# A change to a kernel

A Trainium2 kernel in raw Bass. Each change is traced through the code before it is run; then its result is given, and at the end why.

## The inputs

From the reference program:

~~~python
D_MODEL = 1024
BATCH = 1
SEQ = 256
DEPTH = 1
DEC_BATCH = 8
DEC_SEQ = 8
PAST_LEN = 2048
PAGE_SIZE = 128
D_MIX = D_MODEL
CONV_W = D_MIX // 2
CONV_GROUPS = 8
CONV_K = 3
LRU_W = D_MIX - CONV_W
LRU_HEADS = 8
LRU_HEAD_DIM = LRU_W // LRU_HEADS
LRU_CONV_K = 4
LRU_C = 8.0
N_EXPERTS = 32
TOP_K = 4
D_FF = D_MODEL
SWIGLU_LIMIT = 7.0
SWIGLU_ALPHA = 1.702
MOE_BLOCK = 128
LN_EPS = 1e-5
RMS_EPS = 1e-6
DEEPNORM_ALPHA = (2.0 * DEPTH) ** 0.25
DEEPNORM_BETA = (8.0 * DEPTH) ** -0.25
IN_COLS = 3 * CONV_W + 2 * LRU_W
kernel_name = "hybrid_conv_rglru_moe_decoder_step"
~~~

The reference program's inputs, by name, type and shape:

~~~text
x_prompt: float32 [1, 256, 1024]
x_sample: float32 [8, 8, 1024]
state_conv_a: float32 [1, 8, 2, 512]
state_conv_b: float32 [1, 8, 3, 512]
state_lru_h: float32 [1, 8, 512]
w_in: float32 [1, 1024, 2560]
conv_a_w: float32 [1, 3, 512]
conv_b_w: float32 [1, 4, 512]
conv_b_b: float32 [1, 512]
lru_wa: float32 [1, 8, 64, 64]
lru_ba: float32 [1, 512]
lru_wi: float32 [1, 8, 64, 64]
lru_bi: float32 [1, 512]
lru_lambda: float32 [1, 512]
gn_a: float32 [1, 512]
gn_b: float32 [1, 512]
w_out: float32 [1, 1024, 1024]
ln1_g: float32 [1, 1024]
ln1_b: float32 [1, 1024]
router_w: float32 [1, 1024, 32]
router_b: float32 [1, 32]
exp_w_gate: float32 [1, 32, 1024, 1024]
exp_b_gate: float32 [1, 32, 1024]
exp_w_up: float32 [1, 32, 1024, 1024]
exp_b_up: float32 [1, 32, 1024]
exp_w_down: float32 [1, 32, 1024, 1024]
exp_b_down: float32 [1, 32, 1024]
ln2_g: float32 [1, 1024]
ln2_b: float32 [1, 1024]
~~~

## The kernel

This version passes the check below. Parts that the changes do not touch are left out, as marked.

~~~python
import itertools
import math
from contextlib import ExitStack
import concourse.bass as bass
from concourse import mybir
P = 128
D = 1024
CH = D // P
SEQ = 256
NB, DS = 8, 8
T = SEQ + NB * DS
TILES = [(0, 128), (128, 128), (256, 64)]
# ... lines 13 to 19 left out
NE, TOPK = 32, 4
UT = 64
MAXU = NE + T * TOPK // UT
TABW = MAXU + 2
HALF = D // 2
SLOTW = 4 * D
NSLOT = 6
ALPHA = 2.0 ** 0.25
# ... lines 28 to 34 stand in the diff
ROW_SA, ROW_SB, ROW_H0, ROW_LG, ROW_LB, ROWS = 13, 29, 53, 61, 63, 65
CHAN = 68
# ... lines 37 to 45 left out
NORM_ORDER = (0, 2, 1)
GI = 4 + 128
BIAS_AFTER = 20
# ... lines 49 to 55 stand in the diff
    ALU, ACT, AX = mybir.AluOpType, mybir.ActivationFunctionType, mybir.AxisListType
    with ExitStack() as ctx:
        def sb(name, shape, dt=fp32):
            return ctx.enter_context(nc.sbuf_tensor(name, shape, dt))
        def sem(name):
            return ctx.enter_context(nc.semaphore(name))
# ... lines 62 to 64 left out
        ln_g = late_pad[:, 3 * D:4 * D]
        xT = sb("xT", [P, CH, T])
        ident = sb("ident", [P, P])
        ones = sb("ones", [P, P])
        ones_bf = sb("ones_bf", [P, P], bf16)
# ... lines 70 to 83 left out
        unit_steps = sb("unit_steps", [P, T // UT - 1])
# ... lines 85 to 88 left out
        ln_b = sb("ln_b", [P, D])
        stats = sb("stats", [P, 3, 12])
        mean_var = sb("mean_var", [P, 3, 2])
        rstd = sb("rstd", [P, 3])
        shift = sb("shift", [P, 3])
        unit_expert = sb("unit_expert", [1, TABW], i32)
        units_through = sb("units_through", [1, NE], i32)
# ... lines 96 to 99 left out
        def carve(parts, *dims):
            n = math.prod(dims)
            v = area[0:parts, at[0]:at[0] + n]
            at[0] += n
            assert at[0] <= AREA, at[0]
            return v if len(dims) == 1 else v.rearrange("p (a b) -> p a b", b=dims[1])
# ... lines 106 to 110 left out
        mult = carve(P, CT, OW)
# ... lines 112 to 131 left out
        unit_area = sb("unit_area", [P, 4 * HALF])
# ... lines 133 to 135 left out
        down_bias = ln_b[:, 0:HALF]
# ... lines 137 to 141 left out
        top_v = carve(P, 3, 8)
# ... lines 143 to 156 left out
        pos = carve(P, 3, NE)
        first_member = carve(P, 3, UT)
        ended = carve(P, NE)
# ... lines 160 to 165 stand in the diff
        rests = [unit_area[:, 0:D], unit_area[:, D:2 * D]]
        xT_flat = xT[:, :, :].rearrange("p c t -> p (c t)")
        mixT_flat = mixT[:, :, :].rearrange("p c t -> p (c t)")
        x_parts = [xT_flat[:, k * HALF:(k + 1) * HALF].bitcast(bf16) for k in range(5)] + \
            [mixT_flat[:, k * HALF:(k + 1) * HALF].bitcast(bf16) for k in range(3)]
        x_rows = mixT_flat[:, 3 * HALF:4 * HALF]
        xTu = mixT_flat[:, 4 * HALF:5 * HALF]
# ... lines 173 to 178 stand in the diff
        bank = [ctx.enter_context(nc.psum_tensor(f"bank{i}", [P, 512], fp32)) for i in range(8)]
        S = {n: sem(n) for n in (
            "params_in gatew_in router_in ln1_in ln2_in "
            "ident_ok four_ok consts_ok pads_ok input_bias_ok hist_ok "
            "xt_psum xt_dve xt_act chan_psum chan_ok lam_dve lam_act lam_ok "
            "proj_done xl_ok gl_ok c_ok bank_dve plain_ok xc_ok gates_psum sig_ok gelu_in gelu_t ath_ok one_m mult_ok "
# ... lines 185 to 192 stand in the diff
            "member_ok slots_ok gathered rows_ok xu_psum xu_ok hu_psum hu_ok y_done y_ok "
            "gate_slot_ok y_hi_ok y_rest_ok y_mid_ok gate_ident_ok gated_ok spread_psum spread_ok seeded combined "
# ... lines 195 to 201 stand in the diff
        half_used = [sem(f"half_used{m}") for m in range(3)]
        product_done = ["gate_done", "up_done", "y_done"]
# ... lines 204 to 206 left out
        experts = [a["exp_w_gate"][0], a["exp_w_up"][0], a["exp_w_down"][0]]
        biases = [a["exp_b_gate"][0], a["exp_b_up"][0], a["exp_b_down"][0]]
        def slot_src(s, e):
            m = experts[s // 2]
            rows = m[e, (s % 2) * HALF:(s % 2 + 1) * HALF, :] if isinstance(e, int) else \
# ... lines 212 to 217 left out
        def logits(t):
            return bank[LOGIT_BANKS[t]][:, 0:NE + 8 - TOPK]
        def sum_bank(t, h_):
            b = bank[SUM_BANKS[t][h_]]
            return b[:, :] if t < 2 else b[UT * h_:UT * h_ + UT, :]
# ... lines 223 to 226 left out
        def _(sp):
# ... lines 228 to 246 left out
            for i in range(3):
                for m in range(2):
                    sp.dma_start(bias_raw[i * NE:(i + 1) * NE, m, :], biases[m]).then_inc(S["bias_in"], 16)
            for s in range(3):
                sp.dma_start(ring[:, s, :], slot_src(s, 0)).then_inc(slot_loaded[s], 16)
            sp.dma_start(router_w[:, :, :], a["router_w"][0].rearrange("(c p) e -> p c e", p=P))\
# ... lines 253 to 258 stand in the diff
            for i, (g, s) in enumerate(IN_GROUPS[3:]):
# ... lines 260 to 269 left out
            sp.wait_ge(S["states_ok"], 1)
# ... lines 271 to 277 left out
            sp.wait_ge(S["states_sb"], 1)
            for name, col, n in (("prompt_conv_a", OUT_PA, 2), ("prompt_conv_b", OUT_PB, 3),
# ... lines 280 to 282 left out
                dst = a[name][0]
# ... lines 284 to 295 stand in the diff
                else:
                    sp.wait_ge(slot_loaded[0], e * 16 + 16)
# ... lines 298 to 305 stand in the diff
                for _, c, end in pieces:
                    i = FIRST_PIECES.index((s, c, end))
                    sp.wait_ge(S["chunks_used"], used * len(FIRST_PIECES) + i)
                    sp.sem_inc(S["sp_step"], 1)
                    sp.dma_start(ring[:, s, c * D:end * D], slot_src(s, 1)[:, c * D:end * D])\
                        .then_inc(first_pieces_in[s], 16)
# ... lines 312 to 323 stand in the diff
            with sp.Fori(3, LOOP_END, len(pads)) as e:
                for k in range(len(pads)):
                    expert = sp.value_load(expert_at[0:1, bass.ds(e + k, 1)], min_val=0, max_val=NE - 1)
# ... lines 327 to 332 left out
            for e, s in itertools.product((NE - 2, NE - 1), range(NSLOT)):
                if s == 0:
                    used = sp.value_load(units_through[0:1, e - 1:e], min_val=1, max_val=MAXU)
                sp.wait_ge(freed[s], used)
# ... lines 337 to 355 left out
            for t, (t0, n) in enumerate(TILES):
                for h_ in range(2):
                    cols = slice(h_ * HALF, (h_ + 1) * HALF)
# ... lines 359 to 366 left out
        def _(pool):
            g = nc.gpsimd
            step = [0]
            def settle(ins):
                step[0] += 1
                ins.then_inc(S["pool_step"], 1)
                pool.wait_ge(S["pool_step"], step[0])
# ... lines 374 to 427 left out
            put(OUT_PA, 2, cv_pad[:, :, S0 - 2:S0])
# ... lines 429 to 447 stand in the diff
                used = pool.value_load(units_through[0:1, before], min_val=1, max_val=MAXU)
                freed = (half_used[0], S["gate_done"], half_used[1], S["up_done"], half_used[2], S["y_done"])
                for s in slots:
                    pool.wait_ge(pad_loaded[s], (e - (s < DIRECT)) * 16)
                    pool.wait_ge(freed[s], used)
                    pool.sem_inc(S["pool_step"], 1)
                    if s > slots[0] or s == 0:
                        before_it = (s - 1) % NSLOT
                        pool.wait_ge(slot_loaded[before_it], (e - (s == 0)) * 16 + 16 * (PRIOR[before_it] + 1))
# ... lines 457 to 459 left out
                    g.tensor_copy(ring[:, s, 3 * D:], src(s)[:, 3 * D:]).then_inc(slot_loaded[s], 16)
# ... lines 461 to 468 left out
            for t in range(2):
                for h_ in range(2):
                    cols = slice(h_ * HALF, (h_ + 1) * HALF)
# ... lines 472 to 475 left out
        def _(act):
            s_ = nc.scalar
            step = [0]
            def settle(ins):
                step[0] += 1
                ins.then_inc(S["act_step"], 1)
                act.wait_ge(S["act_step"], step[0])
# ... lines 483 to 558 left out
            def states_copied():
                act.wait_ge(S["states_psum"], 1)
                s_.copy(states_out, bank[2][0:OUTS, :]).then_inc(S["states_sb"], 1)
            def x1t(t, h_, count):
                act.wait_ge(S["x1t_psum"], count)
                s_.copy(xT[:, 4 * h_:4 * h_ + 4, t * P:(t + 1) * P],
                        bank[((2, 3), (4, 5))[t][h_]][:, :].rearrange("p (c n) -> p c n", c=4))\
                    .then_inc(S["x1t_act"], 1)
            def logit_parts(t):
                n = TILES[t][1]
                act.wait_ge(S["part_psum"], NORM_ORDER.index(t) + 1)
                s_.copy(logit_part[:, t, 0:n], bank[LOGIT_BANKS[t]][:, 0:n]).then_inc(S["part_ok"], 1)
            def root(t):
                n = TILES[t][1]
                act.wait_ge(S["var_ok"], NORM_ORDER.index(t) + 1)
                s_.activation(rstd[0:n, t:t + 1], rstd[0:n, t:t + 1], ACT.Sqrt).then_inc(S["rstd_ok"], 1)
            def normed(t, cols):
                n = TILES[t][1]
                act.wait_ge(S["shift_ok"], NORM_ORDER.index(t) + 1)
                s_.activation(x[0:n, t, cols], x[0:n, t, cols], ACT.Identity, bias=shift[0:n, t:t + 1],
                              scale=rstd[0:n, t:t + 1]).then_inc(S["norm_ok"], 1)
# ... lines 580 to 582 left out
            x1t(0, 1, 1)
# ... lines 584 to 589 stand in the diff
            root(1)
# ... lines 591 to 612 stand in the diff
                act.wait_ge(S["rest_ok"], t + 1)
                s_.copy(x_parts[3 * t + 1], rests[t]).then_inc(S["mid_ok"], 1)
# ... lines 615 to 624 stand in the diff
                t = g // 2
                if t == 0:
# ... lines 627 to 633 stand in the diff
                s_.activation(sig, bank[0][:, :], ACT.Sigmoid, scale=SWISH).then_inc(S["sig_done"], 1)
                if more_to_come:
                    act.wait_ge(S["gathered"], u + 2)
                    s_.copy(x_rows, bank[3][:, :]).then_inc(S["rows_ok"], 1)
                if not more_to_come:
                    for half, b in enumerate((3, 0)):
                        cols = slice(half * 2 * P, (half + 1) * 2 * P)
                        act.wait_ge(S["hu_psum"], u + 1 + half)
                        s_.copy(hTu[:, cols], bank[b][:, cols]).then_inc(S["hu_ok"], 1)
                else:
# ... lines 644 to 651 stand in the diff
                act.wait_ge(S["y_done"], u + 1)
                act.wait_ge(S["gate_slot_ok"], u + 1)
                if not more_to_come:
                    for q in range(2):
                        cols = slice(q * 2 * P, (q + 1) * 2 * P)
                        s_.mul(y_last[:, cols], bank[1][:, cols], gate_slot[:, 0:1]).then_inc(S["y_ok"], 1)
                    return
                s_.mul(y_parts[0], bank[1][:, :], gate_slot[:, 0:1]).then_inc(S["y_hi_ok"], 1)
                act.wait_ge(S["y_rest_ok"], u + 1)
                s_.copy(y_parts[1], bank[1][:, :]).then_inc(S["y_mid_ok"], 1)
# ... lines 662 to 664 left out
            for t in range(2):
                act.wait_ge(S["ln2_var"], t + 1)
                s_.activation(rstd[:, t:t + 1], rstd[:, t:t + 1], ACT.Sqrt).then_inc(S["ln2_rstd"], 1)
                act.wait_ge(S["ln2_rstd"], t + 1)
                for h_ in range(2):
                    cols = slice(h_ * HALF, (h_ + 1) * HALF)
# ... lines 671 to 676 left out
        def _(dve):
            v = nc.vector
            step = [0]
            def settle(ins):
                step[0] += 1
                ins.then_inc(S["dve_step"], 1)
                dve.wait_ge(S["dve_step"], step[0])
# ... lines 684 to 734 left out
            dve.wait_ge(S["bias_in"], 96)
# ... lines 736 to 738 left out
            v.tensor_tensor(bias_parts[0:NE], bias_raw[0:NE], bias_parts[0:NE], ALU.subtract)\
                .then_inc(S["bias_split"], 1)
            v.tensor_copy(bias_sel[:, :], four_ident[0:3 * NE, 0:1].to_broadcast([3 * NE, UT])).then_inc(S["sel_ok"], 1)
            arg = tmp[:, :, 0:T]
            dve.wait_ge(S["gl_ok"], CT)
# ... lines 744 to 750 stand in the diff
                    last = v.tensor_tensor(dst[:, part, :], router_w[:, part, :],
# ... lines 752 to 854 left out
            def inverse_variance(t, n, s):
                settle(v.bn_aggr(mean_var[0:n, t, :], stats[0:n, t, :].rearrange("p (a b) -> p a b", b=6)))
                settle(v.tensor_scalar(rstd[0:n, t:t + 1], mean_var[0:n, t, 1:2], LN_EPS, None, ALU.add))
                v.reciprocal(rstd[0:n, t:t + 1], rstd[0:n, t:t + 1]).then_inc(S[s], 1)
            def base_logits(t):
                n, i = TILES[t][1], NORM_ORDER.index(t)
                dve.wait_ge(S["rstd_ok"], i + 1)
                v.tensor_scalar(shift[0:n, t:t + 1], mean_var[0:n, t, 0:1], rstd[0:n, t:t + 1], -1.0,
                                ALU.mult, ALU.mult).then_inc(S["shift_ok"], 1)
# ... lines 864 to 875 stand in the diff
                dve.wait_ge(S["lru_left"], 3)
# ... lines 877 to 879 left out
            def half_residual(t, h_, done):
                cols = slice(h_ * HALF, (h_ + 1) * HALF)
                dve.wait_ge(S["out_psum"], done)
                v.scalar_tensor_tensor(x[:, t, cols], bank[CONV_BANKS[t][h_]][:, :], rms[:, 3 + t:4 + t], x[:, t, cols],
# ... lines 884 to 898 stand in the diff
                    .then_inc(S["chosen_ok"], 1)
                v.tensor_scalar(gsum[:, t:t + 1], top_v[:, t, 0:1], -1.0, None, ALU.mult).then_inc(S["top_ok"], 1)
            residual(0)
            settle(v.memset(ends[:, 0:1], 0.0))
            residual(2)
# ... lines 904 to 932 stand in the diff
                dve.wait_ge(S["slots_ok"], done)
                v.tensor_tensor(member[:, :, :], iota_s[:, :].unsqueeze(1).to_broadcast([P, 3, UT]),
                                slot_in_unit[:, :].unsqueeze(2).to_broadcast([P, 3, UT]), ALU.is_equal)\
                    .then_inc(S["member_ok"], 1)
            dve.wait_ge(S["rank_psum"], 4)
# ... lines 938 to 947 left out
            v.reduce_sum(expert_col, ended, AX.X).then_inc(S["expert_col_ok"], 1)
# ... lines 949 to 963 left out
            def gated_members(src, e):
                v.tensor_copy(scatter[:, :, :].rearrange("p t (h s) -> p t h s", h=2),
                              src[:, :, :].unsqueeze(2).to_broadcast([P, 3, 2, UT]))
# ... lines 967 to 973 stand in the diff
            settle(v.reduce_sum(gsum[:, 3:6], gate_of, AX.X))
# ... lines 975 to 978 left out
            settle(v.tensor_tensor(gate_rest, gate_of, gate_parts[:, :, :, 0], ALU.subtract))
            settle(v.tensor_copy(gate_parts[:, :, :, 1], gate_rest))
# ... lines 981 to 988 stand in the diff
                v.tensor_tensor(rests[t], x[:, t, :], x_parts[3 * t], ALU.subtract).then_inc(S["rest_ok"], 1)
            dve.wait_ge(S["rest_ok"], 2)
            dve.wait_ge(S["mid_ok"], 1)
            v.tensor_tensor(x_parts[2], rests[0], x_parts[1], ALU.subtract).then_inc(S["parts_ok"], 1)
            dve.wait_ge(S["parts_ok"], 1)
# ... lines 994 to 999 stand in the diff
            dve.wait_ge(S["rest_ok"], 3)
# ... lines 1001 to 1010 stand in the diff
                v.tensor_scalar(bank[0][:, :], bank[0][:, :], LIMIT, None, ALU.min).then_inc(S["gate_free"], 1)
# ... lines 1012 to 1017 left out
                dve.wait_ge(S["up_done"], u + 1)
                if not then:
                    dve.wait_ge(S["glu_ok"], u + 1)
                    for half in range(2):
# ... lines 1022 to 1024 left out
                        dve.wait_ge(S["up_free"], u + 1 + half)
# ... lines 1026 to 1080 left out
        def _(pe):
# ... lines 1082 to 1203 left out
            def router(t, chunks, copied):
                t0, n = TILES[t]
# ... lines 1206 to 1216 left out
            def stay_warm(n, b=6):
                for _ in range(n):
                    mm(bank[b][:, 0:CH * NE], ident[:, :], router_w[:, :, :].rearrange("p c e -> p (c e)"),
                       start=True, stop=True)
# ... lines 1221 to 1227 left out
            router(0, whole, 2).then_inc(S["part_psum"], 1)
            x1t(1, upper, 4)
            logit_sum(0)
            router(2, whole, 3).then_inc(S["part_psum"], 1)
            router(1, lower, 4)
            router(1, upper, 5).then_inc(S["part_psum"], 1)
            logit_sum(2)
            logit_sum(1)
            states_rows()
# ... lines 1237 to 1270 stand in the diff
            members_of(rank_of[1], 0, every, True)
            members_of(rank_of[1], 2, every, False)
            rank_in_tile(rank_of[1], 1, every, False)
            for t, (t0, n) in enumerate(TILES):
# ... lines 1275 to 1282 stand in the diff
                        last = mm(bank[3][side * UT:(side + 1) * UT, :], member[:, k // 3, :],
                                  x_parts[k][:, side * HALF:(side + 1) * HALF], start=k == 0, stop=k == 7,
                                  skip_group_check=True)
                last.then_inc(S["gathered"], 1)
            def transposed(b, src, s):
                for c in range(4):
                    last = nc.tensor.transpose(bank[b][:, c * P:(c + 1) * P],
                                               src.rearrange("p (k c) -> p c k", c=4)[:, c, :], ident[:, :])
# ... lines 1291 to 1317 stand in the diff
                        pe.wait_ge(slot_loaded[2 * m + hf], e * 16 + 16 * (PRIOR[2 * m + hf] + 1))
                    w = slot(2 * m + hf)
                    for c in range(4):
                        if pieces and m == 2 and (hf, c) == (0, 2):
# ... lines 1322 to 1327 stand in the diff
                            last = mm(bank[b][side * UT:(side + 1) * UT, :], lhsT,
                                      w[:, c, side * HALF:(side + 1) * HALF],
# ... lines 1330 to 1335 stand in the diff
                            between()
                last.then_inc(S[s], 1)
            def biased(b, m):
                for side in range(2):
                    last = mm(bank[b][side * UT:(side + 1) * UT, :], bias_sel[:, :],
# ... lines 1341 to 1347 stand in the diff
                    mm(sum_bank(t, h_), gates_T[rows, cols], down_bias[rows, :],
                       start=False, stop=False, skip_group_check=True)
            def combine(u):
                pe.wait_ge(S["spread_ok"], u + 1)
                pe.wait_ge(S["y_ok"], u + 1)
                for t, (t0, n) in enumerate(TILES):
                    for k in range(3):
                        for h_ in range(2):
                            rows = slice(UT * h_, UT * h_ + UT)
                            mm(sum_bank(t, h_), spread[rows, t, 4:4 + n], y_parts[k][rows, :],
                               start=False, stop=False, skip_group_check=True)
            def last_combine():
                pe.wait_ge(S["spread_ok"], n_last + 1)
                stay_warm(1, 0)
                for t, (t0, n) in enumerate(TILES):
                    for q in range(2):
                        if t == 0:
                            pe.wait_ge(S["y_ok"], n_last + 1 + q)
                        cols = slice(q * 2 * P, (q + 1) * 2 * P)
                        for h_ in range(2):
                            rows = slice(UT * h_, UT * h_ + UT)
# ... lines 1369 to 1381 stand in the diff
                    pe.wait_ge(S["low_zero"], 1)
                    pe.wait_ge(S["member_ok"], u + 4)
                    gather()
                def members_spread(b):
                    pe.wait_ge(S["glu_ok"], u + 1)
                    pe.wait_ge(S["gated_ok"], u + 1)
                    for t, (t0, n) in enumerate(TILES):
                        last = mm(bank[b][:, t * GI:t * GI + 4 + n], scatter[0:n, t, :],
                                  gate_and_ident[0:n, t, 0:4 + n], start=True, stop=True)
                    last.then_inc(S["spread_psum"], 1)
                if not more_to_come:
                    stay_warm(2, 3)
                    for half, b in enumerate((3, 0)):
                        pe.wait_ge(S["hid_ok"], u + 1 + half)
                        for c in (2 * half, 2 * half + 1):
                            last = nc.tensor.transpose(bank[b][:, c * P:(c + 1) * P],
                                                       hid.rearrange("p (k c) -> p c k", c=4)[:, c, :], ident[:, :])
                        last.then_inc(S["hu_psum"], 1)
                    pe.wait_ge(S["hu_ok"], u + 1)
                    product(1, 2, hTu, "y_done", e, between=lambda: members_spread(3), pieces=True)
                    return
                pe.wait_ge(S["hid_ok"], u + 1)
                transposed(1, hid, "hu_psum")
                pe.wait_ge(S["rows_ok"], u + 2)
                transposed(3, x_rows, "xu_psum")
                members_spread(0)
                pe.wait_ge(S["hu_ok"], u + 1)
                product(1, 2, hTu, "y_done", e)
            def later_units(first, end):
                with pe.Fori(first, end) as before:
# ... lines 1412 to 1418 stand in the diff
            gated_biases()
# ... lines 1420 to 1446 left out
~~~

## The check

Each version is built for the chip and then run in the instruction-level simulator with its race detector on. The run must end, and the outputs must be finite and agree with the reference within bounds. A version can fail by a data race, a semaphore race, a deadlock, NaN or inf, wrong values, a read of memory that it has not written, or a refusal by the build. The simulator fills memory that was never written with NaN and refuses most reads of bytes that still belong to an earlier tile.

## Change 1, to the kernel above

~~~diff
--- before.py
+++ after.py
@@ -28,7 +28,6 @@
 LIMIT, SWISH = 7.0, 1.702
 LN_EPS, RMS_EPS = 1e-5, 1e-6
 BELOW, TAKEN = -3e38, 3e38
-X1_SHARES = (1, 2, 1)
 LRU_C = 8.0
 GELU_A, GELU_B = 0.044715, math.sqrt(2.0 / math.pi)
 ROW_WA, ROW_WB, ROW_CB, ROW_BA, ROW_BI, ROW_LAM, ROW_GA, ROW_GB = 0, 3, 7, 8, 9, 10, 11, 12
@@ -49,7 +48,8 @@
 EARLY, LATE, LATER_BY = slice(2, 10), slice(10, 18), 8
 LOOP_END = 28
 DIRECT = 2
-FIRST_PIECES = [(0, 0, 1), (0, 1, 2), (1, 0, 2)]
+FIRST_PIECES = [(s, c, c + 1) for s in range(2) for c in range(3)]
+FIRST_T_BANKS = (5, 2)
 def hybrid_layer(nc, a):
     fp32, bf16 = mybir.dt.float32, mybir.dt.bfloat16
     i32, u32 = mybir.dt.int32, mybir.dt.uint32
@@ -160,6 +160,9 @@
         expert_col = carve(P, 1)
         first_place = carve(P, 3)
         gate_rest = carve(P, 3, NE)
+        first_steps = carve(1, T // UT - 1)
+        first_more = carve(1, 1)
+        down_raw = unit_area[:, 3 * HALF - HALF // 2:4 * HALF - HALF // 2]
         hTu, hid, sig, y_most = (unit_area[:, i * HALF:(i + 1) * HALF] for i in range(4))
         spread_last, y_last = y_most[:, 0:3 * GI - UT], sig
         y_parts = [y_most.bitcast(bf16)[:, 0:HALF], y_most.bitcast(bf16)[:, HALF:], y_least]
@@ -173,6 +176,9 @@
         states_out = mixT_flat[0:OUTS, 0:CW]
         bias_raw = mixT_flat[0:3 * NE, 0:2 * D].rearrange("p (m n) -> p m n", m=2)
         chosen = sb("chosen", [P, 3, NE], bf16)
+        first_chosen = sb("first_chosen", [P, 4], bf16)
+        norm_cols = sb("norm_cols", [P, 2, 8])
+        first_units = sb("first_units", [1, 1], i32)
         expert_at = sb("expert_at", [1, NE], i32)
         gate_part = sb("gate_part", [P, 3])
         slot_in_unit = sb("slot_in_unit", [P, 3])
@@ -185,8 +191,8 @@
             "x_scaled h_ok sqb_ok rmsb_psum rmsb_in rmsb_ok yb_ok conv_ok gained_ok squared sqa_ok rmsa_psum rmsa_in rmsa_ok "
             "cv_ok states_ok states_psum states_sb states_dma "
             "lru_psum lru_left out_psum resid_ok chunks_used var_ok rstd_ok shift_ok norm_ok "
-            "x1t_psum x1t_act part_psum part_ok logit_psum top_ok exp_ok chosen_ok rank_psum "
-            "expert_col_ok expert_psum tab_ok bias_in bias_split gu_bias_used down_bias_in gates_T_psum gates_T_ok "
+            "x1t_psum x1t_act part_psum part_ok logit_psum top_ok exp_ok chosen_ok first_chosen_ok rank_psum "
+            "expert_col_ok expert_psum tab_ok bias_in bias_split gu_bias_used down_bias_in down_ready gates_T_psum gates_T_ok "
             "hi_ok rest_ok mid_ok low_zero parts_ok "
             "sel_ok "
             "gate_done gate_free up_done up_free sig_done glu_ok hid_ok banks_open "
@@ -195,7 +201,7 @@
             "ln2_centred ln2_var ln2_rstd ln2_scaled out_dma dve_step act_step pool_step sp_step").split()}
         slot_loaded = [sem(f"slot_loaded{i}") for i in range(NSLOT)]
         pad_loaded = [sem(f"pad_loaded{i}") for i in range(NSLOT)]
-        x_in, x1_ok, ln2_ok = ([sem(f"{n}{t}") for t in range(3)] for n in ("x_in", "x1_ok", "ln2_ok"))
+        x_in, ln2_ok = ([sem(f"{n}{t}") for t in range(3)] for n in ("x_in", "ln2_ok"))
         arrived = [sem(f"arrived{c}") for c in range(CH)]
         piece_in = {3: {0: arrived[0], 3: arrived[1]}, 5: {0: arrived[2], 3: arrived[3]}}
         first_pieces_in = [arrived[4], arrived[5]]
@@ -253,6 +259,13 @@
                 .then_inc(S["router_in"], 16)
             sp.dma_start(router_b[:, :], a["router_b"].partition_broadcast(P).rearrange("p o n -> p (o n)"))\
                 .then_inc(S["router_in"], 16)
+            for i, name in enumerate(("ln1_g", "ln1_b")):
+                sp.dma_start(norm_cols[:, i, :].rearrange("p (s c) -> p s c", c=4),
+                             a[name][0].rearrange("(s p c) -> p s c", s=2, c=4)).then_inc(S["router_in"], 16)
+            for g in range(4):
+                h_ = g % 2
+                sp.dma_start(down_raw[g * NE:(g + 1) * NE, :], a["exp_b_down"][0][:, h_ * HALF:(h_ + 1) * HALF])\
+                    .then_inc(S["down_bias_in"], 16)
             for v, name in ((ln_g, "ln1_g"), (ln_b, "ln1_b")):
                 sp.dma_start(v[:, :], a[name].partition_broadcast(P).rearrange("p o n -> p (o n)"))\
                     .then_inc(S["ln1_in"], 16)
@@ -284,12 +297,6 @@
                 if "conv" in name:
                     dst = dst.rearrange("b k c -> (b k) c")
                 sp.dma_start(dst, states_out[col:col + n, :]).then_inc(S["states_dma"], 16)
-            for t in range(3):
-                sp.wait_ge(x1_ok[t], X1_SHARES[t])
-            for g in range(4):
-                h_ = g % 2
-                sp.dma_start(down_bias[g * NE:(g + 1) * NE, :], a["exp_b_down"][0][:, h_ * HALF:(h_ + 1) * HALF])\
-                    .then_inc(S["down_bias_in"], 16)
             def pad_load(s, e, dst, expert):
                 if s < NSLOT - 1:
                     sp.wait_ge(slot_loaded[s + 1], e * 16 + 16 * PRIOR[s + 1])
@@ -298,8 +305,7 @@
                 sp.sem_inc(S["sp_step"], 1)
                 sp.dma_start(dst, slot_src(s, expert)).then_inc(pad_loaded[s], 16)
             sp.wait_ge(S["tab_ok"], 1)
-            used = sp.value_load(units_through[0:1, 0:1], min_val=1, max_val=MAXU)
-            second = sp.value_load(expert_at[0:1, 2:3], min_val=0, max_val=NE - 1)
+            used = sp.value_load(first_units[0:1, 0:1], min_val=1, max_val=MAXU)
             sp.sem_inc(S["chunks_used"], len(FIRST_PIECES) - 1)
             for s, done in ((0, half_used[0]), (1, S["gate_done"])):
                 pieces = [p for p in FIRST_PIECES if p[0] == s]
@@ -312,12 +318,14 @@
                 sp.wait_ge(done, used)
                 sp.sem_inc(S["sp_step"], 1)
                 sp.dma_start(ring[:, s, end * D:], slot_src(s, 1)[:, end * D:]).then_inc(first_pieces_in[s], 16)
-            sp.wait_ge(first_pieces_in[0], 64)
+            sp.wait_ge(first_pieces_in[0], 80)
             sp.sem_inc(slot_loaded[0], 16)
+            sp.wait_ge(S["tab_ok"], 2)
+            second = sp.value_load(expert_at[0:1, 2:3], min_val=0, max_val=NE - 1)
             sp.wait_ge(S["seeded"], 6)
-            sp.wait_ge(S["parts_ok"], 3)
+            sp.wait_ge(S["rest_ok"], 3)
             sp.dma_start(pad_of(2, 0), slot_src(0, second)).then_inc(pad_loaded[0], 16)
-            sp.wait_ge(first_pieces_in[1], 48)
+            sp.wait_ge(first_pieces_in[1], 80)
             sp.sem_inc(slot_loaded[1], 16)
             for s in range(1, NSLOT):
                 pad_load(s, 2, pad_of(2, s), second)
@@ -429,19 +437,10 @@
             for j in range(CT):
                 last = put_samples(j, OUT_SA, 2, cv_pad[:, j, samples], SEG - 2)
             last.then_inc(S["states_ok"], 1)
-            pool.wait_ge(S["ln1_in"], 32)
-            pool.wait_ge(S["norm_ok"], 1)
-            pool.wait_ge(x1_ok[0], 1)
-            settle(g.tensor_tensor(x[0:UT, 2, :], x[0:UT, 2, :], ln_g[0:UT, :], ALU.mult))
-            g.tensor_tensor(x[0:UT, 2, :], x[0:UT, 2, :], ln_b[0:UT, :], ALU.add).then_inc(x1_ok[2], 1)
-            pool.wait_ge(x1_ok[2], 1)
-            pool.wait_ge(S["norm_ok"], 2)
-            settle(g.tensor_tensor(x[:, 1, 0:HALF], x[:, 1, 0:HALF], ln_g[:, 0:HALF], ALU.mult))
-            g.tensor_tensor(x[:, 1, 0:HALF], x[:, 1, 0:HALF], ln_b[:, 0:HALF], ALU.add).then_inc(x1_ok[1], 1)
-            pool.wait_ge(x1_ok[1], 2)
+            pool.wait_ge(S["states_ok"], 1)
             pool.wait_ge(S["out_psum"], 4)
             g.memset(x_parts[7][UT:P, :], 0.0).then_inc(S["low_zero"], 1)
-            pool.wait_ge(S["tab_ok"], 1)
+            pool.wait_ge(S["tab_ok"], 2)
             pool.wait_ge(S["parts_ok"], 3)
             pool.wait_ge(S["low_zero"], 1)
             def move_pads(e, before, src, slots=range(NSLOT)):
@@ -584,6 +583,7 @@
             act.wait_ge(S["x1t_psum"], 2)
             s_.copy(xT[:, :, 2 * P:T], bank[0][:, :].rearrange("p (c n) -> p c n", c=CH)).then_inc(S["x1t_act"], 1)
             normed(2, slice(0, D))
+            normed(0, slice(0, D))
             x1t(1, 0, 3)
             logit_parts(0)
             x1t(1, 1, 4)
@@ -591,22 +591,29 @@
             logit_parts(2)
             logit_parts(1)
             normed(1, slice(0, HALF))
+            normed(1, slice(HALF, D))
+            states_copied()
+            act.wait_ge(S["gathered"], 1)
+            s_.copy(x_rows, bank[7][:, :]).then_inc(S["rows_ok"], 1)
+            act.wait_ge(S["router_in"], 64)
+            def scaled_members(c, side, b):
+                cols, k = slice(c * P + side * UT, c * P + side * UT + UT), 4 * side + c
+                return s_.activation(xTu[:, cols], bank[b][:, cols], ACT.Identity, bias=norm_cols[:, 1, k:k + 1],
+                                     scale=norm_cols[:, 0, k:k + 1])
+            for side in range(2):
+                for c in range(4):
+                    act.wait_ge(S["xu_psum"], c // 2 + 1)
+                    scaled_members(c, side, FIRST_T_BANKS[c // 2]).then_inc(S["xu_ok"], 1)
             for i, t in enumerate(NORM_ORDER):
-                if i == 2:
-                    states_copied()
                 act.wait_ge(S["top_ok"], i + 1)
                 s_.activation(exps[:, t, :], logits(t)[:, 0:NE], ACT.Exp, bias=gsum[:, t:t + 1])\
                     .then_inc(S["exp_ok"], 1)
             def high_part(t):
                 n = TILES[t][1]
-                act.wait_ge(x1_ok[t], X1_SHARES[t])
+                act.wait_ge(S["norm_ok"], 4)
                 s_.copy(x_parts[3 * t][0:n, :], x[0:n, t, :]).then_inc(S["hi_ok"], 1)
             act.wait_ge(S["out_psum"], 4)
             high_part(0)
-            act.wait_ge(S["gathered"], 1)
-            s_.copy(x_rows, bank[7][:, :]).then_inc(S["rows_ok"], 1)
-            act.wait_ge(S["xu_psum"], 1)
-            s_.copy(xTu, bank[3][:, :]).then_inc(S["xu_ok"], 1)
             high_part(1)
             high_part(2)
             for t in range(2):
@@ -615,10 +622,6 @@
             act.wait_ge(S["rest_ok"], 3)
             s_.copy(x_parts[7][0:UT, :], rests[0][0:UT]).then_inc(S["mid_ok"], 1)
             s_.copy(x_parts[6][UT:P, :], rests[0][0:UT]).then_inc(S["mid_ok"], 1)
-            act.wait_ge(S["banks_open"], 1)
-            for t in range(2):
-                for h_ in range(2):
-                    s_.mul(sum_bank(t, h_), x[:, t, h_ * HALF:(h_ + 1) * HALF], ALPHA).then_inc(S["seeded"], 1)
             act.wait_ge(S["gates_T_psum"], 1)
             for g in range(4):
                 rows = slice(g * NE, (g + 1) * NE)
@@ -627,7 +630,7 @@
                     s_.copy(gates_T[rows, P:], bank[3][0:NE, 2 * P:T])
                 last = s_.copy(gates_T[rows, 0:P], bank[3][0:NE, t * P:(t + 1) * P])
             last.then_inc(S["gates_T_ok"], 1)
-            act.wait_ge(S["tab_ok"], 1)
+            act.wait_ge(S["tab_ok"], 2)
             n_last = act.value_load(last_unit[0:1, 0:1], min_val=NE - 1, max_val=MAXU - 1)
             def unit(u, more_to_come):
                 act.wait_ge(S["gate_free"], u + 1)
@@ -644,8 +647,10 @@
                     act.wait_ge(S["hu_psum"], u + 1)
                     s_.copy(hTu, bank[1][:, :]).then_inc(S["hu_ok"], 1)
                 if more_to_come:
-                    act.wait_ge(S["xu_psum"], u + 2)
-                    s_.copy(xTu, bank[3][:, :]).then_inc(S["xu_ok"], 1)
+                    act.wait_ge(S["xu_psum"], u + 3)
+                    for c, side in itertools.product(range(4), range(2)):
+                        last = scaled_members(c, side, 3)
+                    last.then_inc(S["xu_ok"], 1)
                 act.wait_ge(S["spread_psum"], u + 1)
                 s_.copy(spread.rearrange("p t n -> p (t n)")[:, 0:3 * GI - UT] if more_to_come else spread_last,
                         bank[0 if more_to_come else 3][:, 0:3 * GI - UT]).then_inc(S["spread_ok"], 1)
@@ -744,7 +749,7 @@
             settle(v.tensor_tensor(arg, gl, gl, ALU.mult))
             settle(v.tensor_scalar(arg, arg, GELU_A, 1.0, ALU.mult, ALU.add))
             v.tensor_tensor(arg, arg, gl, ALU.mult).then_inc(S["gelu_in"], 1)
-            dve.wait_ge(S["router_in"], 32)
+            dve.wait_ge(S["router_in"], 64)
             for dst, row in ((gained_w, ROW_LG), (shifted_w, ROW_LB)):
                 for h_ in range(2):
                     part = slice(4 * h_, 4 * h_ + 4)
@@ -864,12 +869,13 @@
                 dve.wait_ge(S["shift_ok"], i + 1)
                 settle(v.scalar_tensor_tensor(logit_base[0:n, t, :], bank[7][0:n, CONST_COL:CONST_COL + NE],
                                               shift[0:n, t:t + 1], logit_offset[0:n], ALU.mult, ALU.add))
-            def affine(t, cols):
-                settle(v.scalar_tensor_tensor(x[:, t, cols], x[:, t, cols], mean_var[:, t, 0:1], ln_g[:, cols],
-                                              ALU.subtract, ALU.mult))
-                v.scalar_tensor_tensor(x[:, t, cols], x[:, t, cols], rstd[:, t:t + 1], ln_b[:, cols],
-                                       ALU.mult, ALU.add).then_inc(x1_ok[t], 1)
             dve.wait_ge(S["ln1_in"], 32)
+            dve.wait_ge(S["down_bias_in"], 64)
+            for g in range(4):
+                rows, half = slice(g * NE, (g + 1) * NE), slice(g % 2 * HALF, (g % 2 + 1) * HALF)
+                last = v.scalar_tensor_tensor(down_bias[rows, :], ln_b[rows, half], ALPHA, down_raw[rows, :],
+                                              ALU.mult, ALU.add)
+            last.then_inc(S["down_ready"], 1)
             def residual(t):
                 n, i = TILES[t][1], NORM_ORDER.index(t)
                 dve.wait_ge(S["out_psum"], i + 1)
@@ -884,15 +890,19 @@
                                        ALU.mult, ALU.add).then_inc(S["resid_ok"], 1)
                 dve.wait_ge(S["resid_ok"], done)
                 settle(v.bn_stats(stats[:, t, 6 * h_:6 * h_ + 6], x[:, t, cols]))
-            def best_experts(t):
+            def first_choice(t):
                 n, i = TILES[t][1], NORM_ORDER.index(t)
                 dve.wait_ge(S["logit_psum"], i + 1)
                 settle(v.scalar_tensor_tensor(logits(t)[0:n, 0:NE], logits(t)[0:n, 0:NE], rstd[0:n, t:t + 1],
                                               logit_base[0:n, t, :], ALU.mult, ALU.add))
                 if n < P:
                     settle(v.tensor_copy(logits(t)[n:P, 0:NE], logits(t)[0:n, 0:NE]))
+                settle(v.max(top_v[:, t, :], logits(t)[:, 0:NE]))
+                v.tensor_tensor(first_chosen[:, t:t + 1], logits(t)[:, 0:1], top_v[:, t, TOPK - 1:TOPK], ALU.is_ge)\
+                    .then_inc(S["first_chosen_ok"], 1)
+            def best_experts(t):
+                dve.wait_ge(S["first_chosen_ok"], 3)
                 v.memset(logits(t)[:, NE:], BELOW)
-                settle(v.max(top_v[:, t, :], logits(t)[:, 0:NE]))
                 settle(v.memset(top_v[:, t, TOPK:], BELOW))
                 settle(v.match_replace(replaced[:, t, :], top_v[:, t, :], logits(t), TAKEN))
                 v.tensor_tensor(chosen[:, t, :], logits(t)[:, 0:NE], replaced[:, t, 0:NE], ALU.not_equal)\
@@ -904,29 +914,31 @@
             half_residual(1, 0, 3)
             base_logits(0)
             base_logits(2)
-            dve.wait_ge(S["x1t_psum"], 1)
-            affine(0, slice(0, D))
             place_of_row = bank[0][:, 0:UT]
             dve.wait_ge(S["x1t_act"], 3)
             v.tensor_scalar(place_of_row, iota_s[:, :], 1.0, None, ALU.add)
             half_residual(1, 1, 4)
             inverse_variance(1, P, "var_ok")
             def first_members(t, rank_at):
-                settle(v.scalar_tensor_tensor(first_place[:, t:t + 1], rank_at, 1.0, chosen[:, t, 0:1], ALU.add, ALU.mult))
+                settle(v.scalar_tensor_tensor(first_place[:, t:t + 1], rank_at, 1.0, first_chosen[:, t:t + 1], ALU.add, ALU.mult))
                 v.tensor_scalar(first_member[:, t, :], place_of_row, first_place[:, t:t + 1], None,
                                 ALU.is_equal).then_inc(S["member_ok"], 1)
             rank = bank[6][:, 0:3 * NE].rearrange("p (t e) -> p t e", e=NE)
-            best_experts(0)
+            first_choice(0)
             base_logits(1)
-            best_experts(2)
+            first_choice(2)
             dve.wait_ge(S["rank_psum"], 1)
             first_members(0, bank[5][:, 0:1])
-            best_experts(1)
+            first_choice(1)
             dve.wait_ge(S["rank_psum"], 2)
             first_members(2, bank[6][:, 0:1])
             dve.wait_ge(S["rank_psum"], 3)
             first_members(1, bank[5][:, 1:2])
-            affine(1, slice(HALF, D))
+            settle(v.tensor_scalar(first_steps, unit_steps[0:1, :], bank[5][0:1, 2:3], None, ALU.is_lt))
+            settle(v.reduce_sum(first_more, first_steps, AX.X))
+            v.tensor_scalar(first_units[:, :], first_more, 1.0, None, ALU.add).then_inc(S["tab_ok"], 1)
+            for t in NORM_ORDER:
+                best_experts(t)
             def members(where, u, done):
                 v.tensor_scalar(slot_in_unit[:, :], where, unit_base[:, u], None, ALU.subtract)\
                     .then_inc(S["slots_ok"], 1)
@@ -967,7 +979,7 @@
                 v.tensor_copy(gate_and_ident[:, :, 0:4].unsqueeze(2), gate_parts[:, :, e, :])\
                     .then_inc(S["gated_ok"], 1)
             dve.wait_ge(S["expert_psum"], 1)
-            v.tensor_scalar(unit_expert[:, :], bank[1][0:1, 0:TABW], float(NE - 1), None, ALU.min)\
+            v.tensor_scalar(unit_expert[:, :], bank[7][0:1, 0:TABW], float(NE - 1), None, ALU.min)\
                 .then_inc(S["tab_ok"], 1)
             dve.wait_ge(S["exp_ok"], 3)
             settle(v.tensor_tensor(gate_of, exps, chosen[:, :, :], ALU.mult))
@@ -981,8 +993,7 @@
             settle(v.tensor_tensor(gate_parts[:, :, :, 2], gate_rest, gate_parts[:, :, :, 1], ALU.subtract))
             dve.wait_ge(S["member_ok"], 3)
             gated_members(first_member, slice(0, 1))
-            dve.wait_ge(S["tab_ok"], 1)
-            dve.wait_ge(S["gathered"], 1)
+            dve.wait_ge(S["tab_ok"], 2)
             dve.wait_ge(S["gated_ok"], 1)
             for t in range(2):
                 dve.wait_ge(S["hi_ok"], t + 1)
@@ -994,6 +1005,12 @@
             dve.wait_ge(S["hi_ok"], 3)
             v.tensor_tensor(rests[0][0:UT], x[0:UT, 2, :], x_parts[6][0:UT, :], ALU.subtract)\
                 .then_inc(S["rest_ok"], 1)
+            dve.wait_ge(S["banks_open"], 1)
+            for t, (t0, n) in enumerate(TILES):
+                for h_ in range(2):
+                    half = slice(h_ * HALF, (h_ + 1) * HALF)
+                    v.scalar_tensor_tensor(sum_bank(t, h_), x[0:n, t, half], ALPHA, ln_g[0:n, half],
+                                           ALU.mult, ALU.mult).then_inc(S["seeded"], 1)
             dve.wait_ge(S["states_dma"], 96)
             dve.wait_ge(S["mid_ok"], 2)
             v.tensor_tensor(x_parts[5], rests[1], x_parts[4], ALU.subtract).then_inc(S["parts_ok"], 1)
@@ -1001,10 +1018,6 @@
             dve.wait_ge(S["mid_ok"], 4)
             v.tensor_tensor(x_parts[7][0:UT, :], rests[0][0:UT], x_parts[7][0:UT, :], ALU.subtract)\
                 .then_inc(S["parts_ok"], 1)
-            dve.wait_ge(S["banks_open"], 1)
-            for h_ in range(2):
-                v.tensor_scalar(sum_bank(2, h_), x[0:UT, 2, h_ * HALF:(h_ + 1) * HALF], ALPHA, None, ALU.mult)\
-                    .then_inc(S["seeded"], 1)
             n_last = dve.value_load(last_unit[0:1, 0:1], min_val=NE - 1, max_val=MAXU - 1)
             def unit(u, then=None):
                 dve.wait_ge(S["gate_done"], u + 1)
@@ -1237,34 +1250,51 @@
             def rank_in_tile(out, t, experts, alone):
                 n = TILES[t][1]
                 before_it = earlier_bf[:, :] if t < 2 else earlier_twice[:, :, :].rearrange("p a n -> p (a n)")
-                return mm(out, before_it, chosen[0:n, t, experts], start=alone, stop=True)
-            def members_of(out, t, experts, first):
+                return mm(out, before_it, experts(t)[0:n], start=alone, stop=True)
+            def members_of(out, t, experts, first, last=False):
                 n = TILES[t][1]
-                return mm(out, ones_bf[0:n, :], chosen[0:n, t, experts], start=first, stop=False)
+                return mm(out, ones_bf[0:n, :], experts(t)[0:n], start=first, stop=last)
             def first_gather(t):
                 n = TILES[t][1]
-                pe.wait_ge(x1_ok[t], X1_SHARES[t])
+                pe.wait_ge(S["norm_ok"], {2: 1, 0: 2, 1: 4}[t])
                 for side in range(2):
                     last = mm(bank[7][side * UT:(side + 1) * UT, :], first_member[0:n, t, :],
                               x[0:n, t, side * HALF:(side + 1) * HALF], start=t == 0, stop=t == 1,
                               skip_group_check=True)
                 return last
-            one, every = slice(0, 1), slice(0, NE)
+            def one(t):
+                return first_chosen[:, t:t + 1]
+            def every(t):
+                return chosen[:, t, :]
             rank_of = [bank[6][:, t * NE:(t + 1) * NE] for t in range(3)]
-            stay_warm(2, 5)
-            pe.wait_ge(S["chosen_ok"], 1)
+            pe.wait_ge(S["first_chosen_ok"], 1)
             rank_in_tile(bank[5][:, 0:1], 0, one, True).then_inc(S["rank_psum"], 1)
-            pe.wait_ge(S["chosen_ok"], 2)
+            pe.wait_ge(S["first_chosen_ok"], 2)
             members_of(bank[6][:, 0:1], 0, one, True)
             rank_in_tile(bank[6][:, 0:1], 2, one, False).then_inc(S["rank_psum"], 1)
             pe.wait_ge(S["member_ok"], 1)
             first_gather(0)
-            pe.wait_ge(S["chosen_ok"], 3)
+            pe.wait_ge(S["first_chosen_ok"], 3)
             members_of(bank[5][:, 1:2], 0, one, True)
             members_of(bank[5][:, 1:2], 2, one, False)
-            rank_in_tile(bank[5][:, 1:2], 1, one, False).then_inc(S["rank_psum"], 1)
+            rank_in_tile(bank[5][:, 1:2], 1, one, False)
+            members_of(bank[5][:, 2:3], 0, one, True)
+            members_of(bank[5][:, 2:3], 2, one, False)
+            members_of(bank[5][:, 2:3], 1, one, False, True).then_inc(S["rank_psum"], 1)
             pe.wait_ge(S["member_ok"], 2)
             first_gather(2)
+            pe.wait_ge(S["member_ok"], 3)
+            first_gather(1).then_inc(S["gathered"], 1)
+            pe.wait_ge(S["rows_ok"], 1)
+            pe.wait_ge(S["tab_ok"], 1)
+            pe.wait_ge(S["states_sb"], 1)
+            for b in FIRST_T_BANKS:
+                for c in range(4):
+                    if FIRST_T_BANKS[c // 2] == b:
+                        last = nc.tensor.transpose(bank[b][:, c * P:(c + 1) * P],
+                                                   x_rows.rearrange("p (k c) -> p c k", c=4)[:, c, :], ident[:, :])
+                last.then_inc(S["xu_psum"], 1)
+            pe.wait_ge(S["chosen_ok"], 3)
             rank_in_tile(rank_of[0], 0, every, True)
             members_of(rank_of[2], 0, every, True)
             rank_in_tile(rank_of[2], 2, every, False)
@@ -1275,8 +1305,6 @@
                 last = mm(bank[6][:, 3 * NE:4 * NE], ones_bf[0:n, :], chosen[0:n, t, :],
                           start=t == 0, stop=t == 2)
             last.then_inc(S["rank_psum"], 1)
-            pe.wait_ge(S["member_ok"], 3)
-            first_gather(1).then_inc(S["gathered"], 1)
             def gather():
                 for k in range(8):
                     for side in range(2):
@@ -1291,27 +1319,25 @@
                 last.then_inc(S[s], 1)
             def open_bank(b):
                 return mm(bank[b][:, :], ones_bf[0:3 * NE, :], bias_parts[:, 0, 0:HALF], start=True, stop=True)
-            pe.wait_ge(S["bias_split"], 1)
-            open_bank(5)
-            pe.wait_ge(S["states_sb"], 1)
-            open_bank(2)
-            pe.wait_ge(S["exp_ok"], 2)
-            pe.wait_ge(S["rows_ok"], 1)
-            transposed(3, x_rows, "xu_psum")
-            pe.wait_ge(S["exp_ok"], 3)
-            open_bank(4)
-            pe.wait_ge(S["expert_col_ok"], 1)
-            mm(bank[1][0:1, 0:TABW], expert_col[0:TABW, :], ident[0:TABW, 0:TABW], start=True, stop=True)\
-                .then_inc(S["expert_psum"], 1)
-            def gates_transposed():
-                pe.wait_ge(S["tab_ok"], 1)
+            def expert_row():
+                pe.wait_ge(S["expert_col_ok"], 1)
+                mm(bank[7][0:1, 0:TABW], expert_col[0:TABW, :], ident[0:TABW, 0:TABW], start=True,
+                   stop=True).then_inc(S["expert_psum"], 1)
+            def banks_opened():
+                pe.wait_ge(S["xu_ok"], 8)
+                open_bank(5)
+                open_bank(2)
+                pe.wait_ge(S["exp_ok"], 3)
+                open_bank(4)
+                pe.wait_ge(S["tab_ok"], 2)
                 open_bank(7)
                 open_bank(6).then_inc(S["banks_open"], 1)
+            def gates_transposed():
                 pe.wait_ge(S["gated_ok"], 1)
                 for t, (t0, n) in enumerate(TILES):
                     last = nc.tensor.transpose(bank[3][0:NE, t0:t0 + n], gate_of[0:n, t, :], ident[0:n, 0:n])
                 last.then_inc(S["gates_T_psum"], 1)
-            def product(b, m, left, s, e, between=None, pieces=False):
+            def product(b, m, left, s, e, between=None, pieces=False, first=False, hooks={}):
                 for hf in range(2):
                     by_piece = pieces and 2 * m + hf in piece_in
                     if not by_piece:
@@ -1322,6 +1348,8 @@
                             pe.wait_ge(S["hu_ok"], n_last + 2)
                         if by_piece and c in piece_in[2 * m + hf]:
                             pe.wait_ge(piece_in[2 * m + hf][c], 32)
+                        if first:
+                            pe.wait_ge(S["xu_ok"], 4 * hf + c + 1)
                         lhsT = left[:, c * P + hf * UT:c * P + hf * UT + UT]
                         end = hf == 1 and c == 3
                         for side in range(2):
@@ -1330,6 +1358,8 @@
                                       start=m == 2 and hf == 0 and c == 0, stop=end, skip_group_check=True)
                         if m == 0 and (hf, c + 1) in [(s_, end_) for s_, _, end_ in FIRST_PIECES]:
                             last.then_inc(S["chunks_used"], 1)
+                        if (hf, c) in hooks:
+                            hooks[hf, c]()
                     if hf == 0:
                         last.then_inc(half_used[m], 1)
                         if between:
@@ -1341,7 +1371,7 @@
                               bias_parts[:, m, side * HALF:(side + 1) * HALF], start=True, stop=False, skip_group_check=True)
                 return last
             def gated_biases():
-                pe.wait_ge(S["down_bias_in"], 64)
+                pe.wait_ge(S["down_ready"], 1)
                 for g, t, h_ in ((0, 0, 0), (1, 0, 1), (2, 1, 0), (3, 1, 1), (0, 2, 0), (1, 2, 1)):
                     rows = slice(g * NE, (g + 1) * NE)
                     cols = slice(0, P) if t < 2 else slice(P, P + UT)
@@ -1369,13 +1399,14 @@
                             last = mm(sum_bank(t, h_)[:, cols], spread_last[rows, t * GI + 4:t * GI + 4 + n],
                                       y_last[rows, cols], start=False, stop=True, skip_group_check=True)
                     last.then_inc(S["combined"], 1)
-            def unit(u, e, results=None, more_to_come=True):
+            def unit(u, e, results=None, more_to_come=True, up_results=None, hooks={}):
                 pe.wait_ge(S["sel_ok"], u + 1)
                 biased(0, 0)
-                pe.wait_ge(S["xu_ok"], u + 1)
-                product(0, 0, xTu, "gate_done", e, between=results)
+                if not up_results:
+                    pe.wait_ge(S["xu_ok"], u + 8)
+                product(0, 0, xTu, "gate_done", e, between=results, first=bool(up_results), hooks=hooks)
                 biased(1, 1).then_inc(S["gu_bias_used"], 1)
-                product(1, 1, xTu, "up_done", e, pieces=not more_to_come)
+                product(1, 1, xTu, "up_done", e, between=up_results, pieces=not more_to_come)
                 if more_to_come:
                     pe.wait_ge(S["gates_T_ok"], 1)
                     pe.wait_ge(S["parts_ok"], 3)
@@ -1412,7 +1443,8 @@
                     e = pe.value_load(unit_expert[0:1, bass.ds(before + 1, 1)], min_val=0, max_val=NE - 1)
                     pe.wait_ge(S["spread_ok"], before + 1)
                     unit(before + 1, e, lambda: combine(before))
-            unit(0, 0, gates_transposed)
+            pe.wait_ge(S["bias_split"], 1)
+            unit(0, 0, up_results=gates_transposed, hooks={(0, 1): expert_row, (1, 0): banks_opened})
             n_last = pe.value_load(last_unit[0:1, 0:1], min_val=NE - 1, max_val=MAXU - 1)
             pe.wait_ge(S["seeded"], 6)
             later_units(0, BIAS_AFTER)
~~~

### Trace

**Step 1. Hunks in order.**
- `X1_SHARES` goes. `FIRST_PIECES` grows from three entries to six. `FIRST_T_BANKS = (5, 2)` is new.
- New carves are `first_steps` and `first_more`, and `down_raw` is `unit_area` columns 1280:1792. New tensors are `first_chosen`, `norm_cols` and `first_units`.
- Semaphores `first_chosen_ok` and `down_ready` arrive; `x1_ok[3]` leaves.
- SP loads `norm_cols` (on `router_in`) and `down_raw` early, and drops the late bias load. `used` comes from `first_units`; the piece totals become 80; `tab_ok` 2, `seeded` 6 and `rest_ok` 3 guard the load of `pad_of(2, 0)`.
- Pool loses its affine work and waits for `tab_ok` 2.
- ACT gains `normed(0)`, a full `normed(1)` and `scaled_members`, and loses the seeding.
- DVE loses `affine`, folds `ln_b` into `down_bias`, splits `best_experts`, computes `first_units`, and seeds six halves.
- PE ranks expert 0 first, transposes into banks 5 and 2, and moves `expert_row`, `banks_opened` and `gates_transposed` inside unit 0.

**Step 2. Piece counts.** SP presets `chunks_used` by 5 and waits for `used * 6 + i`. Each unit increments after (0,0), (0,1), (0,2), (1,0), (1,1) and (1,2). After `used - 1` units the value is 6·used − 1, and piece i of the last unit raises it to 6·used + i, in list order. With used = 1 and i = 0 the target is 6, the preset plus one.

Is 80 right for `first_pieces_in`? The old totals, 64 for two pieces plus the rest and 48 for one piece plus the rest, both imply a base of 16 on `arrived`. Three pieces plus the rest now give 16 + 48 + 16 = 80 for both slots.

**Step 3. `tab_ok`.** DVE alone increments it: first with `first_units`, then with `unit_expert`. Readers of `last_unit`, `expert_at` and `units_through` now wait for 2: SP before `second`, ACT, Pool, DVE, and PE through `banks_opened`. SP reads only `first_units` after 1.

Does the value agree? `unit_steps` has four entries. `first_more` counts steps below the expert-0 total in bank 5 column 2, plus 1, so 320 members give at most 5. The lines defining the steps are left out; 64, 128, 192, 256 fits `T // UT - 1`.

**Step 4. The normalised x.** Could `normed(0)` overwrite x while PE still transposes it? ACT has passed `act.wait_ge(S["x1t_psum"], 2)`, and the removed DVE affine asked only for 1. `normed(1, slice(HALF, D))` follows `x1t(1, 1, 4)`. `norm_ok` counts tile 2, tile 0, then two halves of tile 1, so `{2: 1, 0: 2, 1: 4}` and the wait for 4 in `high_part` are exact. All writes to `norm_ok` come from ACT in order.

**Step 5. Gain and bias by column.** Row `side*64 + slot` of `x_rows` transposes to column c·128 + side·64 + slot, and partition k holds feature side·512 + 4k + c. `norm_cols` uses `"(s p c) -> p s c"`, so index 4·side + c has that same feature. Empty slots receive the bias, finite, and have no member to scatter to. `router_in` receives four DMAs of 16, and both printed readers wait for 64.

**Step 6. `xu_psum` and `xu_ok`.** The two first transposes give 2, and unit u waits for u + 3. ACT posts eight increments, side 0 with c 0..3, then side 1; `product` waits for 4·hf + c + 1, the same order. Unit 1 needs 9, which is 8 plus its single increment. Unit n_last needs n_last + 8. `xTu` is rewritten only after PE's transpose, itself behind the up product on a queue where the Trainium skill's TensorE page says matmuls complete in program order.

**Step 7. Rank banks.** Bank 5 columns 1 and 2 are written after PE waited for `member_ok` 1, so DVE's read of column 0 is finished. The column 2 group opens after the column 1 group is complete. Starting it clears bits, not data, as the Trainium skill's PSUM page says, so column 1 survives.

The transposes over bank 5 wait for `tab_ok` 1, after DVE read column 2. Those over bank 2 wait for `states_sb`. Bank 6 is rewritten after `member_ok` 3. Bank 7 is overwritten by the first gather only after `member_ok` 1, which DVE gives after `base_logits(1)`.

**Step 8. Unit 0 runs early.** Is bank 0 still read as `place_of_row`? PE has passed `member_ok` 3. Bank 7 for `expert_row` is free by `rows_ok` 1. Banks 5 and 2 are opened after `xu_ok` 8, bank 4 after `exp_ok` 3, and 7 and 6 after `tab_ok` 2. `LOGIT_BANKS` is left out, but any logit in bank 1 or 3 is freed by `exp_ok` 3, ahead of `biased(1, 1)` and `gates_transposed`.

**Step 9. Is there a cycle?** DVE `best_experts` needs only `first_chosen_ok` 3. PE needs `rows_ok`, `states_sb`, then `chosen_ok` 3, giving `rank_psum` 4. ACT finishes `scaled_members` on PE's two transposes, then the exponentials on `top_ok`. PE reaches `expert_row`; DVE answers with `tab_ok` 2; `banks_opened` passes.

DVE posts `gated_ok` and `rest_ok` before its wait for `banks_open`. ACT's mid copies need only `rest_ok`, and its gate copies come after them. DVE's `parts_ok` 3 follows seeding, and PE asks for it only after the up product. The chain closes without a loop.

**Step 10. Seeding and biases.** The bank holds α·x·`ln_g`; `down_bias` holds raw + α·`ln_b`, and normalised gates restore one α·`ln_b`. Group g uses half g % 2, matching `gated_biases`. In-place rows are disjoint by group and both SBUF inputs start in the same quadrant. `open_bank` sets the bits over the full banks, so later matmuls add onto the seed. Both seed inputs start at partition 0. `ln_g` lives in `late_pad`; SP waits for `seeded` 6 before the first pad load into it, `pad_of(2, 0)`.

**Step 11. Split choice.** `first_chosen` is read back only after `rank_psum`, which implies its increment. `top_v` is settled before the comparison, and `best_experts` waits for `first_chosen_ok` 3 before overwriting its tail. The comparison has one PSUM input and writes bf16 to SBUF.

**Step 12. `down_raw`.** It lands early in `unit_area`. Lines 133 to 135 may alias those columns and are left out. Among printed users, `rests[1]` and `sig` come much later, behind DVE's own read.

**Step 13. Forecast.** No fault follows from the printed lines. The riskiest new access is the late read of `ln_g` inside `late_pad` during seeding, closed by `sp.wait_ge(S["seeded"], 6)`. The remaining doubt is the early DMA into `unit_area` and the unseen carve layout. A pass is expected.

Verdict before the run: it passes the check (chance of passing: 83 in 100).

### Result

The version passed the check. It also gave the right result on a Trainium2 chip.

## Why change 1 passed

A near version failed with a data race:

~~~text
PsumBankConflict: PSUM bank conflict (core 0): DVE WRITE(bank6) and the earlier PE WRITE(bank6) both use PSUM bank 6, partitions 0-31, and nothing orders them: the earlier instruction is PE instruction #383 and engine DVE is only synchronized with PE instructions through #366.
Prior Instruction I-2611 :  PE Matmult out=[dt.float32@bank6_set:[[512, 128], [1, 512]]] in=[dt.bfloat16@bias_parts_set:[[2048, 96], [1, 512]], dt.bfloat16@ones_bf_set:[[128, 96], [1, 128]]] start_tensor_calc=True stop_tensor_calc=True tile_size=(128, 128) tile_position=(0, 0)  update:S[banks_open]++1
[cut]
~~~

From that version to this one:

~~~diff
--- before.py
+++ after.py
@@ -1334,5 +1334,4 @@
                 open_bank(6).then_inc(S["banks_open"], 1)
             def gates_transposed():
-                open_bank(6).then_inc(S["banks_open"], 1)
                 pe.wait_ge(S["gated_ok"], 1)
                 for t, (t0, n) in enumerate(TILES):
~~~

The easy place to break is bank 6, opened by PE and then seeded by DVE. In this version `banks_opened` holds the one `open_bank(6).then_inc(S["banks_open"], 1)`. DVE passes `dve.wait_ge(S["banks_open"], 1)` and seeds, and PE waits at `pe.wait_ge(S["seeded"], 6)` before the later units.

The near version kept a second copy of that line in `gates_transposed`. The first copy already satisfied DVE's wait, so nothing ordered the second opening with DVE's seeding. The message says so: PE #383, a bank 6 matmul that updates `banks_open`, against a DVE write, with DVE synchronized only through #366. The distance fits. After hook `(1, 0)` PE issues 6 more gate matmuls, 2 from `biased(1, 1)` and 8 from the first half of the up product, 16 in all. If #366 is the first opening, the second is #383. That the DVE write is the seed is likely; the message does not name it.

The PSUM skill page gives the rule: two engines may not touch one bank and quadrant at once. The message supplies the missing order. What the second opening would do to a seed already written is not run.

The trace in hindsight. The forecast was right. Steps 8 and 9 decided it: bank 6 opened after `tab_ok` 2, and DVE waiting for `banks_open` before seeding. One item of step 1 is wrong: `gates_transposed` was already inside unit 0, as `unit(0, 0, gates_transposed)`, and the change moves it from the gate product to the up product. The trace did not check that `banks_open` has a single increment, nor quote `pe.wait_ge(S["seeded"], 6)`; step 13 named `ln_g` in `late_pad` as riskiest instead. Recounts hold: 6·used − 1, the totals of 80, `u + 3` and `u + 8`. Step 2's base of 16 was inferred. Steps 3, 8 and 12 leaned on left-out lines: the `unit_steps` values, `LOGIT_BANKS`, and users of `unit_area`. The pass and the correct chip result settle those doubts for this input.

To carry over. When a PSUM bank's opening moves to an earlier point in PE's stream, check that no copy stays at the old place: a semaphore wait met by the first increment does not order a second write to the same bank.
